# A change to a kernel

A Trainium2 kernel in Tile. Each change is traced through the code before it is run; then its result is given, and at the end why.

## The inputs

From the reference program:

~~~python
D_MODEL = 1024
BATCH = 1
SEQ = 1024
DEPTH = 1
DEC_BATCH = 1
DEC_SEQ = 32
PAST_LEN = 512
CHUNK = 64
D_A = D_MODEL
CONV_A_WIDTH = 31
D_INNER = 2 * D_MODEL
SSM_HEAD_DIM = 64
SSM_HEADS = D_INNER // SSM_HEAD_DIM
SSM_GROUPS = 4
SSM_STATE = 128
CONV_B_WIDTH = 4
D_XBC = D_INNER + 2 * SSM_GROUPS * SSM_STATE
PLE_DIM = 256
IN_SIZES = (D_A, D_A, D_A, D_INNER, D_XBC, SSM_HEADS, D_MODEL, D_MODEL, D_MODEL)
D_IN_TOTAL = sum(IN_SIZES)
DEEPNORM_ALPHA = (2 * DEPTH) ** 0.25
DEEPNORM_BETA = (8 * DEPTH) ** -0.25
LN_EPS = 1e-5
kernel_name = "conformer_mamba2_gated_stream_step"
_first_inputs = setup_inputs
_narrow_inputs = setup_inputs
~~~

The reference program's inputs, by name, type and shape:

~~~text
x_prompt: float32 [1, 1024, 1024]
x_sample: float32 [1, 32, 1024]
cache_conv_a: float32 [1, 1, 30, 1024]
cache_conv_b: float32 [1, 1, 3, 3072]
state_ssm: float32 [1, 1, 32, 64, 128]
p_prompt: float32 [1, 1, 1024, 256]
p_sample: float32 [1, 1, 32, 256]
w_in: float32 [1, 1024, 11296]
b_in: float32 [1, 11296]
conv_a_w: float32 [1, 31, 1024]
conv_a_b: float32 [1, 1024]
norm_a_g: float32 [1, 1024]
norm_a_b: float32 [1, 1024]
w_a_out: float32 [1, 1024, 1024]
conv_b_w: float32 [1, 4, 3072]
conv_b_b: float32 [1, 3072]
dt_bias: float32 [1, 32]
a_log: float32 [1, 32]
d_skip: float32 [1, 32]
gnorm_w: float32 [1, 2048]
w_b_out: float32 [1, 2048, 1024]
w_out: float32 [1, 1024, 1024]
w_ple: float32 [1, 256, 1024]
ln_g: float32 [1, 1024]
ln_b: float32 [1, 1024]
~~~

## The kernel

This version passes the check below. Parts that the changes do not touch are left out, as marked.

~~~python
from collections import deque, defaultdict
import numpy as np
import concourse.bacc as bacc
import concourse.bass as bass
import concourse.tile as tile
from concourse import mybir
from concourse.bass_utils import run_bass_kernel_spmd
F32 = mybir.dt.float32
F32R = mybir.dt.float32r
AF = mybir.ActivationFunctionType
ALU = mybir.AluOpType
P = 128
TP, TS = 1024, 32
NT = TP + TS
GN = NT // 3
GR = [(g * GN, (g + 1) * GN) for g in range(3)]
D = 1024
EPS = 1e-5
ALPHA = 2.0 ** 0.25
KA, KB = 31, 4
LA, LB = KA - 1, KB - 1
WA, WB = NT + LA, NT + LB
O_VAL, O_GLU, O_GATE, O_Z, O_X = 0, 1024, 2048, 3072, 5120
O_B, O_C, O_DT, O_GA, O_GB, O_GP = 7168, 7680, 8192, 8224, 9248, 10272
GATE_OFF = (O_GATE, O_GP, O_GA, O_GB)
G_GATE, G_GA, G_GB = 0, 16, 24
NH = NT // 2
HN = NH // 2
def pair_tiles():
    gate = lambda n: ("gate", n, GATE_OFF[n // 8] + 128 * (n % 8))
# ... lines 31 to 43 stand in the diff
C_BIN = 0
C_CAW = C_BIN + len(TILES)
C_CAB = C_CAW + 8 * KA
# ... lines 47 to 52 left out
C_LNG = C_GNW + 16
C_LNB = C_LNG + 8
C_DT = C_LNB + 8
# ... lines 56 to 63 stand in the diff
        self.free, self.tag, self.stored = [], {}, {}
    def add(self, pool, names, at=0.0):
        self.free.extend((at, pool, n) for n in names)
# ... lines 67 to 80 left out
def emit(nc, tc, I, O, ctx):
    cpool = ctx.enter_context(tc.tile_pool(name="const", bufs=1))
    tpool = ctx.enter_context(tc.tile_pool(name="t", bufs=1))
    dpool = ctx.enter_context(tc.tile_pool(name="scr", bufs=1, space=bass.MemoryType.DRAM))
    cur = [0]
    T, U = Units(cur), Units(cur)
    T.add(tpool, [f"t{i}" for i in range(22)])
    U.add(tpool, [f"u{i}" for i in range(7)])
    guards = [tc.tile_pool(name="x4", bufs=1), tc.tile_pool(name="pw", bufs=1, side="right")]
    xpool, ppw = (g.__enter__() for g in guards)
    psguard = [tc.tile_pool(name="ps0", bufs=1, space=bass.MemoryType.PSUM)]
# ... lines 92 to 96 left out
    def new_psum(name):
        psguard[0].__exit__(None, None, None)
        psguard[0] = tc.tile_pool(name=name, bufs=1, space=bass.MemoryType.PSUM, reuse_waits="tile")
        pspool[0] = psguard[0].__enter__()
    def tget(shape=(P, NT), dtype=F32, name="t"):
        old = lambda x: min(f[0] for f in x.free) if x.free else 1e9
        first = len(T.free) > 0 if cur[0] < S_CL + 12 else old(T) <= old(U)
        return (T if first else U).get(list(shape), dtype, name)
    def tput(*ts):
        for t in ts:
            (T if id(t) in T.tag else U).put(t)
# ... lines 108 to 113 left out
    def tt(out, a, b, op):
        dve[0] += 144 + 1.053 * width(out)
        nc.vector.tensor_tensor(out, a, b, op)
    def stt(out, a, s, b, op0, op1):
        dve[0] += 200 + 1.053 * width(out)
        nc.vector.scalar_tensor_tensor(out, a, s, b, op0, op1)
    def tsc(out, a, s1, s2, op0, op1=None):
# ... lines 121 to 125 left out
    def act(out, a, f=AF.Copy, **kw):
        nc.scalar.activation(out, a, f, **kw)
    def load(dst, src):
        nc.sync.dma_start(dst, src)
    def store(dst, src, *tiles):
        (nc.sync if cur[0] < S_CL else nc.gpsimd).dma_start(dst, src)
        for x in (T, U):
            x.stored.update((id(t), cur[0]) for t in tiles)
        tput(*tiles)
    def mm(out, l, r, start=True, stop=True, more=False):
        nc.tensor.matmul(out, l, r, start=start, stop=stop, skip_group_check=more)
# ... lines 137 to 144 left out
    small = cpool.tile([P, 64], F32, name="small")
# ... lines 146 to 156 left out
    d_gate = dpool.tile([32, P, NT], F32, name="d_gate")
    d_ple = dpool.tile([8, P, NT], F32, name="d_ple")
    d_row = dpool.tile([12, NT], F32, name="d_row")
# ... lines 160 to 165 stand in the diff
    d_expa = dpool.tile([32, NT], F32, name="d_expa")
# ... lines 167 to 173 stand in the diff
        todo[(s, stage)].append((fn, a))
    def run(s, stage):
        lst = todo.pop((s, stage), [])
        for fn, a in lst:
            fn(*a)
    def run_fill(limit):
        while fill and dve[0] < limit:
            it = fill.popleft()
# ... lines 182 to 187 stand in the diff
        if S_WO <= s < S_WO + 2:
            src = d_wo[s - S_WO]
        if src is not None:
            t = wpool.tile([P, 1024], F32, tag="wraw", name=f"wraw{s}", bufs=2)
            load(t, src)
            wraw[s] = t
    def w_split(s):
# ... lines 195 to 197 left out
        hi = wpool.tile([P, 1024], F32R, tag="whi", name=f"whi{s}", bufs=2)
        act(hi, raw)
        lo = wpool.tile([P, 1024], F32R, tag="wlo", name=f"wlo{s}", bufs=2)
        tt(lo, raw, hi[:, :].bitcast(F32), ALU.subtract)
        wsplit[s] = (hi, lo)
    def three(ps, wh, wl, xh, xl, first, last, more=False):
# ... lines 204 to 212 left out
    def slot(s, nm, nk, rhs, evac):
        dve[0] = 0.0
        run(s, "ld0")
        w_load(s + 2)
        run(s, "ld")
        run(s, "st")
        run(s, "d0")
        w_split(s + 1)
        run(s, "a0")
        run(s, "d1")
        ws = wsplit.pop(s)
        if isinstance(ws, list):
            W = lambda q, i: ws[i // 4][q][:, i % 4 * P:i % 4 * P + P]
        else:
            W = lambda q, i: ws[q][:, i * P:i * P + P]
        spread = todo.pop((s, "dx"), [])
        n = 0
        for mi in range(nm):
            for g, (c0, c1) in enumerate(GR):
                ps = psum(bank())
                for k in range(nk):
                    xh, xl = rhs[k]
                    i = mi * nk + k
                    three(ps[:, :GN], W(0, i), W(1, i), xh[:, c0:c1], xl[:, c0:c1], k == 0, k == nk - 1)
                evac(mi, g, ps[:, :GN])
                for fn, a in spread[len(spread) * n // (3 * nm):len(spread) * (n + 1) // (3 * nm)]:
                    fn(*a)
                n += 1
                if n == nm:
                    run(s, "a1")
                elif n == 2 * nm:
                    run(s, "pm")
                    run(s, "a2")
        run(s, "d2")
        run_fill(14200.0 if ("pe", s) in busy else 11000.0)
        run(s, "pe")
        run(s, "end")
    def rows_pe(src):
        ps = psum(5)
        for g, (c0, c1) in enumerate(GR):
            mm(ps[32 * g:32 * g + 32, :GN], ones[:, :32], src[:, c0:c1])
        return ps
    def rows_copy(ps, dst, scale=1.0):
        for g, (c0, c1) in enumerate(GR):
# ... lines 257 to 264 left out
    def rstd_chain(get_v, scale, s, done):
        q = {}
        i = rows[0]
        rows[0] += 2
        o = 11 * 3 * (i // 2 % 2)
        sm = lambda k: root_t[:96, o + RC * k:o + RC * k + RC]
        def stats():
            q["v"] = get_v()
            q["ps"] = rows_pe(q["v"])
        def row():
            rows_copy(q["ps"], q["v"])
        def root():
            act(sm(1), sm(0), AF.Sqrt, bias=epsb[:96], scale=scale)
            tsc(sm(0), sm(0), scale, EPS, ALU.mult, ALU.add)
            nc.vector.reciprocal(sm(1), sm(1))
            newton(sm(1), sm(0), sm(2))
        def move_row():
            store(d_row[i:i + 1, :], q["v"][0:1, :])
            load(sm(0), d_row[i].rearrange("(p c) -> p c", p=96))
            tput(q["v"])
        def move_root():
            store(d_row[i + 1].rearrange("(p c) -> p c", p=96), sm(1))
            done(i + 1)
        at(s + 1, "pm", stats)
        at(s + 1, "a2", row)
        at(s + 1, "end", move_row)
        at(s + 2, "a1", root)
        at(s + 2, "end", move_root)
    H = 32
    X = [(T.get([P, NT], F32R, f"x{k}h"), T.get([P, NT], F32R, f"x{k}l")) for k in range(8)]
    TX = {}
    def tx_get(n, shape=(P, 4, NH)):
        return tuple(xpool.tile(list(shape), F32R, tag=f"{n}{q}", name=f"{n}{q}_{len(shape)}_{shape[1]}", bufs=1) for q in "hl")
# ... lines 298 to 300 left out
    RTAG = {"r11": 1, "r12": 1, "r22": 1, "s1": 1, "s2": 2, "s3": 1}
    def raw_tile(tag, name):
        return ppw.tile([P, 512], F32, tag=tag, name=name, bufs=RTAG[tag])
    def split_tile(j, name):
        return tuple(ppw.tile([P, 512], F32R, tag=f"o{j}{q}", name=f"{name}{q}", bufs=1) for q in "hl")
    def wq_load(i):
        wq.append([raw_tile(("r12", "s1", "r22", "s2")[i], f"wq{i}")])
        load(wq[i][0], I["wp"][i])
    def wq_split(i):
# ... lines 310 to 314 left out
    def p_split(k, g):
        c0, c1 = GR[g]
# ... lines 317 to 319 left out
    for g, (c0, c1) in enumerate(GR):
# ... lines 321 to 323 left out
    R = {}
    def r_quad(i, j):
        R[i, j] = []
        for q in range(2):
            u = tget((P, 2, NH), F32, "xraw")
            k = 4 * i + 2 * q
            load(u, I["xT"][k * P:(k + 2) * P, NH * j:NH * j + NH].rearrange("(k p) c -> p k c", p=P))
            R[i, j].append(u)
    r_quad(0, 0)
    r_quad(0, 1)
    w0 = ppw.tile([P, 8, H], F32, tag="o0h", name="w0", bufs=1)
    wdt = xpool.tile([P, 1024], F32R, tag="t3h", name="wdt", bufs=1)
    wd3 = wdt[:, :].rearrange("p (k c) -> p k c", k=8)
    nc.gpsimd.memset(wd3[:, :, 64:].bitcast(F32), 0.0)
    load(w0, I["wdt"])
    r_quad(1, 0)
    r_quad(1, 1)
    load(par, I["par"])
    wq_load(2)
    wq_load(3)
    def wdt_split():
        act(wd3[:, :, :H], w0)
        tt(wd3[:, :, H:2 * H], w0, wd3[:, :, :H].bitcast(F32), ALU.subtract)
    pr, pw = {}, {}
    PARTS = {"r11": ("11",), "r12": ("12",), "r22": ("22",), "s1": ("21", "22"), "s3": ("21", "11"), "s2": ("11", "21", "22")}
    def pw_src(i, q):
        return I["w1"][2 * i + (q[0] == "2"), :, 512 * (q[1] == "2"):512 * (q[1] == "2") + 512]
# ... lines 351 to 357 stand in the diff
    def pw_hi(i, j, n):
        if i < len(PAIRS):
            pw[i, j] = split_tile(j, f"w{i}_{j}")
            act(pw[i, j][0], pr[i, n])
    def pw_lo(i, j, n):
# ... lines 363 to 403 left out
        src, dst = xq[n]
# ... lines 405 to 414 left out
    def x_sum(n, q):
        r11, r12, r21, r22 = (R[i][q] if i in R else None for i in ((0, 0), (0, 1), (1, 0), (1, 1)))
        if n == "D1":
            tt(r11, r11, r12, ALU.subtract)
        elif n == "T3":
            tt(r12, r22, r12, ALU.subtract)
        elif n == "N2":
            stt(r22, r22, -1.0, r11, ALU.mult, ALU.subtract)
        else:
            stt(r21, r22, -1.0, r21, ALU.mult, ALU.subtract)
    def x_put(i):
        tput(*R.pop(i))
    banks = [3, 4, 5, 6, 7]
    pls = {}
    def ple_group(m, g):
        c0, c1 = GR[g]
        ps = psum(bank())
        wh, wl = wq[m // 2]
# ... lines 433 to 447 stand in the diff
        for g, (c0, c1) in enumerate(GR):
            for j, x in enumerate(X[k]):
                mm(dtps[g][:, :GN], wdt[:, k * P:(k + 1) * P], x[:, c0:c1], k == 0 and j == 0, k == 7 and j == 1)
    NQ = NT // 4
# ... lines 452 to 474 stand in the diff
    def dt2():
        e, t, z2, q = dtt["e"][:, :NQ], dtt["t"][:, :NQ], dtt["t"][:, NQ:2 * NQ], dtt["t"][:, 2 * NQ:3 * NQ]
        tsc(t, e, -1.0, 2.0, ALU.mult, ALU.add)
# ... lines 478 to 487 left out
    def dt3():
        p96, z2, cum = (tget((P, NT), F32, n) for n in ("p96", "dts", "dtc"))
        dtt.update(p96=p96, z2=z2, cum=cum)
# ... lines 491 to 497 left out
    def dt4():
# ... lines 499 to 540 left out
    def dt8b():
# ... lines 542 to 544 left out
    def dt8c():
        load(decb[:, :, :], d_dec[:, :].partition_broadcast(P))
    def dt9():
        p96 = dtt["p96"]
        dtt["ps"] = []
        both = psum("A", (P, 2, 512))
        for half, (a, b) in enumerate(((0, 5), (5, 9))):
# ... lines 552 to 556 left out
            dtt["ps"].append(ps)
        drop("p96")
    def dt10():
        for ps, (a, b) in zip(dtt["ps"], ((0, 5), (5, 9))):
            n = min(b, 8) - a
# ... lines 562 to 576 stand in the diff
    wq_split(0)
    for g in range(3):
        for k in range(2):
            p_split(k, g)
    wq_split(1)
# ... lines 582 to 608 stand in the diff
    for q in range(2):
        t_split("t3", (0, 1), q)
    x_put((0, 1))
    pw_hi(0, 4, "s3")
    pw_lo(0, 4, "s3")
    pw_load(1, "s3")
# ... lines 615 to 621 stand in the diff
        return [[(lambda ps, f=lambda u: u: ps[:, :, :HN], t[:, NH * h_:NH * h_ + NH].rearrange("p (g c) -> p g c", g=2))]
                for h_ in range(2)]
    def padded(t, off, tail):
        a = off + NH
        return [[(lambda ps: ps[:, :, :HN], t[:, off:a].rearrange("p (g c) -> p g c", g=2))],
                [(lambda ps: ps[:, 0, :HN], t[:, a:a + HN]), (lambda ps: ps[:, 1, :HN - TS], t[:, a + HN:off + TP]),
                 (lambda ps: ps[:, 1, HN - TS:HN], t[:, tail:tail + TS])]]
    OPND = (lambda k, q: X[k][q][:, :NH], lambda k, q: X[k][q][:, NH:], lambda k, q: TX["n2"][q][:, k, :],
            lambda k, q: X[4 + k][q][:, :NH], lambda k, q: TX["t3"][q][:, k, :], lambda k, q: X[4 + k][q][:, NH:],
            lambda k, q: TX["t4"][q][:, k, :])
    def pair_slot(s, oa, ob, ba, bb):
        i = s - 1
# ... lines 634 to 645 stand in the diff
            for g in range(2):
                c = slice(g * HN, g * HN + HN)
# ... lines 648 to 657 stand in the diff
                for p_, d in oa[1]:
                    act(d, p_(B), AF.Identity, bias=ba)
            elif j == 4:
                for p_, d in ob[1]:
                    act(d, p_(B), AF.Identity, bias=bb, scale=-1.0)
# ... lines 663 to 665 left out
            if j == 0:
# ... lines 667 to 669 left out
                run(s, "d0")
                run(s, "a0")
                run(s, "d1")
            elif j == 2:
                run(s, "a1")
# ... lines 675 to 682 stand in the diff
                    tt(d, d, e, ALU.subtract)
            elif j == 6:
                for p_, d in oa[1]:
                    tt(d, d, p_(C), ALU.add)
            prep_act(i, j)
# ... lines 688 to 694 stand in the diff
        def __init__(self, ap):
            self.ap = ap
        def __getitem__(self, i):
            return self.ap[i]
    ca, ln = {}, {}
    def conv_a_ready(t, s):
        u, sg = ca[t]
        def gate():
# ... lines 703 to 710 left out
        acc = {}
# ... lines 712 to 722 left out
        def end():
# ... lines 724 to 739 left out
        at(s, "d2", later)
    def ssd_group(g, s0, XS, Bt_, Ct_):
        st = {}
        hT = {}
        pend = {}
# ... lines 745 to 751 stand in the diff
            sl = conv_chunks(i)
            nt = sl.stop - sl.start
            st[i] = {}
            def load_l(i=i, sl=sl, nt=nt):
                L = tget((P, 1024), F32, "L")
# ... lines 757 to 765 left out
            def load_e(i=i, sl=sl, nt=nt):
# ... lines 767 to 770 left out
                src = d_expa[8 * g:8 * g + 8, sl].rearrange("(j u) l -> u j l", u=2)
# ... lines 772 to 781 left out
            def prep(i=i, nt=nt):
                d = st[i]
                pX, pB = d["pX"], d["pB"]
                M = sp.tile([P, 640], F32, tag="M", name=f"M{g}_{i}", bufs=2)
                X = sp.tile([P, 512], F32, tag="X", name=f"X{g}_{i}", bufs=1)
# ... lines 787 to 820 left out
            def update(i=i, sl=sl, nt=nt):
                d = st[i]
                y, S = d["y"], d["S"]
                hc = hcols(i)
                act(hc, S)
                for j in range(4):
                    stt(XS[j][:, sl], XS[j][:, sl], col(C_DSK + 4 * g + j), y[:, j * P:j * P + nt], ALU.mult, ALU.add)
                if i >= 7:
                    at(cur[0] + 1, "st", lambda: store(O["ssm"][i - 7, :, 512 * g:512 * g + 512], hc))
                if i == 8:
                    at(cur[0] + 1, "st", lambda: tput(hT["t"]))
            at(s0 + i, "ld0", load_l)
# ... lines 833 to 839 stand in the diff
            todo[(s0 + i + 1, "pe")].insert(0, (pe_d, ()))
            at(s0 + i + 2, "d0", update)
        at(s0 + 10, "d0", lambda: tput(Bt_[0], Ct_[0]))
    XSs, BCs, sgs, zst = {}, {}, {}, {}
    def piece_copy(dst, off, tail, ps, g, f, **kw):
        c0, c1 = GR[g]
        n = min(c1, TP) - c0
# ... lines 847 to 853 stand in the diff
            act(acc[0], vin[:, 0:WB], AF.Identity, bias=col(C_CBB + ct), scale=col(C_CBW + ct * KB))
        def tap(j):
            stt(acc[0], vin[:, j:j + WB], col(C_CBW + ct * KB + j), acc[0], ALU.mult, ALU.add)
        def out():
# ... lines 858 to 876 stand in the diff
        q = {"z": zt}
        def away():
            store(d_z[4 * g + j], zt, zt)
# ... lines 880 to 907 stand in the diff
        load(cw[m], I["w_out"][m])
    def cw_sum(m):
        o = 0 if m == 0 else 8
# ... lines 911 to 918 left out
    def cw_center(m):
        w3 = cw[m][:, :].rearrange("p (k c) -> p k c", k=8)
        tt(w3, w3, wsum[:, 8:].unsqueeze(2).to_broadcast([P, 8, P]), ALU.subtract)
    def cw_store(m):
        t = cw.pop(m)
        store(d_wo[m], t, t)
    def cb_sum(m, t):
        if m == 0:
            cb["S"] = tget(name="cbS")
# ... lines 928 to 933 stand in the diff
        rows_copy(cb["ps"], cb["S"], 1.0 / D)
    def cb_away():
        store(d_row[10:11, :], cb["S"][0:1, :], cb["S"])
    def cb_back():
        cb["S"] = tget(name="cbS")
        load(cb["S"], d_row[10:11, :].partition_broadcast(P))
    def cb_load(m):
        cb[m] = tget(name="cb")
        load(cb[m], d_base[m])
    def cb_center(m):
        tt(cb[m], cb[m], cb["S"], ALU.subtract)
    def cb_store(m):
        t = cb.pop(m)
# ... lines 947 to 965 stand in the diff
            yrb[k // 4] = tget(name="yrb")
            load(yrb[k // 4], d_row[yrow[k // 4]:yrow[k // 4] + 1, :].partition_broadcast(P))
        yraw[k] = tget(name="yraw")
        load(yraw[k], d_yn[k])
    def y_hi(k):
        rb = yrb[k // 4]
# ... lines 972 to 974 left out
        yq[k // 4].append((tget((P, NT), F32R, f"y{k}h"), tget((P, NT), F32R, f"y{k}l")))
        act(yq[k // 4][k % 4][0], yraw[k])
    def y_lo(k):
        hi, lo = yq[k // 4][k % 4]
# ... lines 979 to 988 stand in the diff
            it = fill.popleft()
            if it is not BREAK:
                it()
    def ca_load(t):
# ... lines 993 to 998 left out
    def ln_center(t):
        tt(cat[t], cat[t], ln["S"], ALU.subtract)
    def ln_square(t):
# ... lines 1002 to 1011 left out
    def ag_load(t):
# ... lines 1013 to 1022 left out
    def u_hi(t):
        us.append((tget((P, NT), F32R, f"u{t}h"), tget((P, NT), F32R, f"u{t}l")))
        act(us[t][0], cat[t])
    def u_lo(t):
        hi, lo = us[t]
        tt(lo, cat[t], hi[:, :].bitcast(F32), ALU.subtract)
        tput(cat[t])
    B = S_OB
    def ln_sum(t):
# ... lines 1032 to 1037 left out
    def ln_rb(i):
        ln["rb"] = tget(name="rb")
        load(ln["rb"], d_row[i:i + 1, :].partition_broadcast(P))
    def ln_away():
        store(d_row[11:12, :], ln["S"][0:1, :], ln["S"])
    def ln_back():
        ln["S"] = tget(name="lnS")
# ... lines 1045 to 1075 stand in the diff
        load(gbs[i], d_gate[src])
    def g_sig(i):
        act(gbs[i], gbs[i], AF.Sigmoid)
# ... lines 1079 to 1090 stand in the diff
        load(wor[m], d_wo[m])
    def wo_split(m):
        hi, lo = tget((P, 1024), F32R, "woh"), tget((P, 1024), F32R, "wol")
        act(hi, wor[m])
        tt(lo, wor[m], hi[:, :].bitcast(F32), ALU.subtract)
# ... lines 1096 to 1104 stand in the diff
        def __getitem__(self, j):
            return XSs[self.base + j]
    BIAS = lambda i: col(C_BIN + i)
    def vin_tile(kind, n):
        vin = tget((P, NT + 2 * LB), F32, "vin")
        ct = n if kind == "xs" else (16 + n if kind == "B" else 20 + n)
        nc.vector.memset(vin[:, :LB], 0.0)
        load(vin[:, LB + TP:2 * LB + TP], I["cache_b"][ct * P:(ct + 1) * P, :])
        if kind != "xs":
            BCs[(kind, n)] = []
        def done(t):
            if kind == "xs":
# ... lines 1117 to 1123 stand in the diff
        load(u[:, LA + TP:2 * LA + TP], I["cache_a"][n * P:(n + 1) * P, :])
        return u
    SSD0 = [S_CL + i for i in (1, 10, 19, 28)]
    def gate_spill(gt, n):
        store(d_gate[n], gt, gt)
    def base_tiles(s, ts, ns):
# ... lines 1130 to 1138 left out
        def mul():
            for t in ts:
                p_ = tmp.pop(0)
                tt(t, t, p_, ALU.mult)
                tput(p_)
        def add():
            for t, m in zip(ts, ns):
                x = tmp.pop(0)
                stt(t, x, ALPHA, t, ALU.mult, ALU.add)
                tput(x)
                cb_sum(m, t)
# ... lines 1150 to 1181 left out
    for i, (ta, tb) in enumerate(PAIRS):
        s = i + 1
        cur[0] = s
        ba, bb = BIAS(2 * i), BIAS(2 * i + 1)
        (kind, n, _), (kb, nb, _) = ta, tb
        if kind == "glu":
            sg = tget(name="sg")
            u = uin_tile(n)
            ca[n] = (u, sg)
# ... lines 1191 to 1200 stand in the diff
                at(s + 1, "st", gate_spill, gb, nb)
        else:
# ... lines 1203 to 1210 stand in the diff
    t2pool = ctx.enter_context(tc.tile_pool(name="t2", bufs=1, reuse_waits="tile"))
    spool = tc.tile_pool(name="ssd", bufs=1, reuse_waits="tile")
    sp = spool.__enter__()
    T.add(t2pool, [f"y{i}" for i in range(3)], cur[0])
# ... lines 1215 to 1220 left out
    for ti, (kind, n, _) in enumerate(CLASSIC):
        s = S_CL + ti
        cur[0] = s
        bias = BIAS(2 * len(PAIRS) + ti)
        if ti == 1:
            guards[1].__exit__(None, None, None)
            t3pool = ctx.enter_context(tc.tile_pool(name="t3", bufs=1, side="right", reuse_waits="tile"))
            T.add(t3pool, [f"z{i}" for i in range(10)], cur[0])
        if kind == "z":
            zt = tget(name="zt")
            def evac(mi, g, ps, zt=zt, bias=bias):
                act(zt[:, GR[g][0]:GR[g][1]], ps, AF.Silu, bias=bias)
            g_ = n // 4
            z_tile(g_, n % 4, zt, max(s + 1, SSD0[g_] + 10 + n % 4 // 2))
        elif kind == "glu":
            sg = sgs[n] = tget(name="sg")
            def evac(mi, g, ps, sg=sg, bias=bias):
                act(sg[:, GR[g][0]:GR[g][1]], ps, AF.Sigmoid, bias=bias)
        elif kind == "val":
            u = uin_tile(n)
            ca[n] = (u, sgs.pop(n))
            def evac(mi, g, ps, u=u, bias=bias):
                piece_copy(u, LA, TP + 2 * LA, ps, g, AF.Identity, bias=bias)
            conv_a_ready(n, s + 1)
        else:
            vin, f = vin_tile(kind, n)
            def evac(mi, g, ps, vin=vin, bias=bias):
                piece_copy(vin, LB, TP + 2 * LB, ps, g, AF.Identity, bias=bias)
            f(s)
            if kind == "xs" and n % 4 == 3:
                g_ = n // 4
                ssd_group(g_, SSD0[g_], Late(4 * g_), BCs[("B", g_)], BCs[("C", g_)])
        slot(s, 1, 8, X, evac)
# ... lines 1254 to 1298 stand in the diff
    TQ = ((0, 268), (268, 536), (536, 800), (800, NT))
    QW = 268
    R = {}
    def r_load(tg):
        c0, c1 = TQ[tg]
# ... lines 1304 to 1315 left out
        ps = psum(b)
# ... lines 1317 to 1326 left out
        act(x, x, AF.Identity, scale=col(C_LNG + m), bias=col(C_LNB + m))
# ... lines 1328 to 1330 left out
        st = [psum(5 + i) for i in range(c)]
# ... lines 1332 to 1355 left out
        c0, c1 = TQ[tg]
# ... lines 1357 to 1389 left out
    tiles = [w[:, :, c:c + P].transpose(1, 0, 2) for _, _, c in TILES]
    w1 = np.stack(tiles).reshape(len(tiles), P, 1024)
    wp = f("w_ple")[0].reshape(2, P, 4, 2, P).transpose(2, 1, 3, 0, 4).reshape(4, P, 512)
    wb = f("w_b_out")[0].reshape(4, 4, P, 4, 2, P).transpose(0, 3, 2, 4, 1, 5).reshape(16, P, 1024)
# ... lines 1394 to 1421 left out
OUTS = {"y": (D, NT), "conv_a": (D, 2, LA), "conv_b": (3072, 2, LB), "ssm": (2, P, 2048)}
def kernel(**inputs):
    from contextlib import ExitStack
    arrays = pack(inputs)
    nc = bacc.Bacc("TRN2", target_bir_lowering=False, num_devices=1, dynamic_dma_scratch_size=1024)
    I = {n: nc.dram_tensor(f"in_{n}", a.shape, mybir.dt.from_np(a.dtype), kind="ExternalInput").ap()
# ... lines 1428 to 1434 stand in the diff
        with tc.manual_schedule():
            emit(nc, tc, I, O, ctx)
    r = run_bass_kernel_spmd(nc, [{f"in_{n}": a for n, a in arrays.items()}], core_ids=[0]).results[0]
    y, ca, cb, ssm = (np.asarray(r[f"out_{n}"]) for n in OUTS)
# ... lines 1439 to 1443 left out
~~~

## The check

Each version is built for the chip and then run in the instruction-level simulator with its race detector on. The run must end, and the outputs must be finite and agree with the reference within bounds. A version can fail by a data race, a semaphore race, a deadlock, NaN or inf, wrong values, a read of memory that it has not written, or a refusal by the build. The simulator fills memory that was never written with NaN and refuses most reads of bytes that still belong to an earlier tile. Tile gives a tile its slot at its first write; tiles of one tag take their slots in the order in which the code first writes them, while other ready work may be reordered; a deadlock over slots is found when the kernel is built.

## Change 1, to the kernel above

~~~diff
--- before.py
+++ after.py
@@ -31,13 +31,15 @@
     G = lambda n: (gate(n), gate(n + 1))
     C = lambda t: (("glu", t, O_GLU + 128 * t), ("val", t, O_VAL + 128 * t))
     X = lambda n: ("xs", n, O_X + 128 * n)
-    return [G(0), G(2), C(0), G(8), G(4), C(1), G(10), G(6), C(2), G(12), G(16), C(3), G(14), G(18), C(4), G(20), G(22), C(5),
-            G(24), G(26), C(6), G(28), G(30), C(7), (("B", 0, O_B), ("C", 0, O_C)), (X(0), X(1)), (X(2), X(3))]
+    Z = lambda n: (("z", n, O_Z + 128 * n), ("z", n + 1, O_Z + 128 * n + 128))
+    return [G(0), G(2), C(0), G(8), G(4), G(10), C(1), G(6), G(12), C(2), Z(14), G(14), C(3), Z(12), G(16), C(4), G(18),
+            C(5), G(20), Z(10), C(6), G(22), C(7), G(24), G(26), G(28), G(30), (("B", 0, O_B), ("C", 0, O_C)),
+            (X(0), X(1)), (X(2), X(3))]
 def slot_tiles():
     z = lambda g: [("z", 4 * g + j, O_Z + 128 * (4 * g + j)) for j in range(4)]
     bcx = lambda g: ([("B", g, O_B + 128 * g), ("C", g, O_C + 128 * g)] +
                      [("xs", 4 * g + j, O_X + 128 * (4 * g + j)) for j in range(4)])
-    return bcx(1) + z(0) + bcx(2) + z(1) + bcx(3) + z(2) + z(3)
+    return z(0)[:2] + bcx(1) + z(0)[2:] + z(1)[:1] + bcx(2) + z(1)[1:] + z(2)[:1] + bcx(3) + z(2)[1:2]
 PAIRS = pair_tiles()
 CLASSIC = slot_tiles()
 TILES = [t for p in PAIRS for t in p] + CLASSIC
@@ -56,8 +58,9 @@
 NPAR = C_DT + 3
 S_CL = 1 + len(PAIRS)
 S_OB = S_CL + len(CLASSIC)
-S_OA = S_OB + 16
-S_WO = S_OA + 8
+S_OA = S_OB + 12
+S_Q3 = S_OA + 8
+S_WO = S_Q3 + 4
 class Units:
     def __init__(self, clock):
         self.clock, self.n = clock, 0
@@ -160,6 +163,7 @@
     d_wo = dpool.tile([8, P, 1024], F32, name="d_wo")
     d_base = dpool.tile([8, P, NT], F32, name="d_base")
     d_yn = dpool.tile([16, P, NT], F32, name="d_yn")
+    d_cbs = dpool.tile([P, NT], F32, name="d_cbs")
     d_z = dpool.tile([16, P, NT], F32, name="d_z")
     d_ca = dpool.tile([8, P, NT], F32, name="d_ca")
     d_accp = dpool.tile([32, NT], F32, name="d_accp")
@@ -167,7 +171,6 @@
     d_dec = dpool.tile([32, 9], F32, name="d_dec")
     todo = defaultdict(list)
     busy = set()
-    heavy = set()
     fill = deque()
     BREAK = object()
     def at(s, stage, fn, *a):
@@ -182,6 +185,7 @@
             if it is BREAK:
                 break
             it()
+    DT9 = 6
     wraw, wsplit = {}, {}
     def w_load(s):
         src = I["w_src"].get(s)
@@ -351,7 +355,7 @@
     def pw_load(i, n):
         if i < len(PAIRS):
             t = pr[i, n] = raw_tile(n, f"{n}_{i}")
-            nc.gpsimd.dma_start(t, pw_src(i, PARTS[n][0]))
+            (nc.gpsimd if cur[0] else nc.sync).dma_start(t, pw_src(i, PARTS[n][0]))
     def pw_add(i, n, k):
         if i < len(PAIRS):
             nc.gpsimd.dma_start(pr[i, n], pw_src(i, (PARTS[n] + ("12",))[k]), accum_op=ALU.add)
@@ -433,15 +437,15 @@
         for k in range(2):
             w = slice((m % 2 * 2 + k) * P, (m % 2 * 2 + k) * P + P)
             three(ps[:, :GN], wh[:, w], wl[:, w], ph[:, k, c0:c1], pl_[:, k, c0:c1], k == 0, k == 1)
-        if g == 0 and m in (0, 2, 4, 7):
-            both = xpool.tile([P, 2, NT], F32, tag={0: "n2l", 2: "t3l", 4: "t3h", 7: "t3l"}[m], name=f"pl{m}", bufs=1)
+        if g == 0 and m in (0, 2, 4):
+            both = xpool.tile([P, 2, NT], F32, tag={0: "n2l", 2: "t3l", 4: "t3h"}[m], name=f"pl{m}", bufs=1)
             pls[m], pls[m + 1] = both[:, 0, :], both[:, 1, :]
-        if g == 0 and m == 6:
+        if g == 0 and m > 5:
             pls[m] = U.get([P, NT], F32, "pl")
         act(pls[m][:, c0:c1], ps[:, :GN])
         if g == 2:
             load(d_ple[m], pls[m])
-            if m == 6:
+            if m > 5:
                 U.put(pls[m])
     dtps = [psum(g) for g in range(3)]
     def dt_products(k):
@@ -452,23 +456,24 @@
     dtt = {}
     def drop(*names):
         tput(*(dtt.pop(n) for n in names))
+    def dt0():
+        t1, e = (tget((P, NT), F32, f"dt{i}") for i in range(2))
+        dtt.update(e=e, t1=t1)
+        for g, (c0, c1) in enumerate(GR):
+            act(t1[:H, c0:c1], dtps[g][H:2 * H, :GN])
+            act(e[:H, c0:c1], dtps[g][:H, :GN])
     def dt1():
-        v, t1, e, t = (tget((P, NT), F32, f"dt{i}") for i in range(4))
-        dtt.update(v=v, t=t, e=e, t1=t1)
+        v, t = (tget((P, NT), F32, f"dt{i}") for i in range(2, 4))
+        dtt.update(v=v, t=t)
+        t1, e = dtt["t1"], dtt["e"]
         tt(small[:H, 40:41], col(C_DT, 1, H), col(C_DT + 1, 1, H), ALU.add)
         act(small[:H, 41:42], col(C_DT + 2, 1, H), AF.Sigmoid)
         act(small[:H, 42:43], col(C_DT + 2, 1, H), AF.Sigmoid, scale=-1.0)
         nc.vector.reciprocal(small[:H, 42:43], small[:H, 42:43])
         tt(small[:H, 41:42], small[:H, 41:42], small[:H, 42:43], ALU.mult)
-        for g, (c0, c1) in enumerate(GR):
-            act(t1[:H, c0:c1], dtps[g][H:2 * H, :GN])
-            a = c0
-            while a < c1:
-                q = a // NQ
-                b = min(c1, (q + 1) * NQ)
-                stt(v[H * q:H * q + H, a - q * NQ:b - q * NQ], dtps[g][:H, a - c0:b - c0], small[:H, 40:41],
-                    t1[:H, a:b], ALU.add, ALU.add)
-                a = b
+        for q in range(4):
+            stt(v[H * q:H * q + H, :NQ], e[:H, q * NQ:(q + 1) * NQ], small[:H, 40:41],
+                t1[:H, q * NQ:(q + 1) * NQ], ALU.add, ALU.add)
         act(t[:, :NQ], v[:, :NQ], AF.Abs)
         act(e[:, :NQ], t[:, :NQ], AF.Sigmoid, scale=-1.0)
         act(v[:, :NQ], v[:, :NQ], AF.Relu)
@@ -562,15 +567,15 @@
             act(tk[:, a:a + n, :], ps[:, :n * 96].rearrange("p (c h) -> p c h", c=n))
             if b == 9:
                 act(tk[:TS, 8, :], ps[:TS, n * 96:n * 96 + 96])
-    for sl_, stage, fn in ((1, "a0", dt2), (1, "a1", dt3), (1, "d2", dt4), (2, "d0", dt5), (2, "d1", dt6), (2, "a1", dt7),
-                           (2, "d2", dt7b), (3, "a0", dt8), (3, "end", dt8b), (4, "end", dt8c), (4, "pe", dt9), (5, "a0", dt10)):
+    for sl_, stage, fn in ((2, "d0", dt1), (3, "d0", dt2), (3, "a1", dt3), (3, "a2", dt4), (4, "d0", dt5), (4, "d1", dt6), (4, "a1", dt7),
+                           (4, "d2", dt7b), (5, "a0", dt8), (5, "end", dt8b), (6, "end", dt8c), (DT9, "pe", dt9), (7, "a0", dt10)):
         at(sl_, stage, fn)
     work = deque()
     def step(n):
         for _ in range(min(n, len(work))):
             f, *a = work.popleft()
             f(*a)
-    for n in ("r11", "s1", "s2", "r12", "s3"):
+    for n in ("r11", "s1", "s2", "s3", "r12"):
         pw_load(0, n)
     for n, k in (("s1", 1), ("s2", 1), ("s3", 1), ("s2", 2)):
         pw_add(0, n, k)
@@ -582,27 +587,36 @@
     xs4 = lambda n: [(x_split, n, k) for k in range(4)]
     xs2 = lambda n: [(x_sum, n, q) for q in range(2)]
     ts2 = lambda n, q: [(t_split, n, q, i) for i in range(2)]
-    work.extend(xs4("B11") + xs4("B12") + xs2("D1") + [(wdt_split,)] + xs4("B21") + xs4("B22") + [(wq_split, 2), (wq_split, 3)])
+    w_ = lambda j, n: [(pw_hi, 0, j, n), (pw_lo, 0, j, n)]
+    work.extend(xs4("B11") + [(wdt_split,)] + xs4("B12") + xs2("D1") + [(wq_split, 2)] + xs4("B21"))
     for m in range(4):
         for g in range(3):
             ple_group(m, g)
             step(2)
     U.put(*praw)
     step(len(work))
+    for k in range(4):
+        dt_products(k)
+    work.extend(xs4("B22") + [(wq_split, 3)] + xs4("D1") + xs2("T3") + w_(0, "r11") + [(pw_load, 1, "r11")] + xs2("N2"))
+    for m in range(4, 6):
+        for g in range(3):
+            ple_group(m, g)
+            step(2)
+    step(len(work))
     pw_load(0, "r22")
-    work.extend(xs2("T3") + xs2("N2") + ts2("n2", (1, 1)) + [(pw_hi, 0, 0, "r11"), (pw_lo, 0, 0, "r11")])
-    step(len(work))
-    for k in range(8):
+    for k in range(4, 8):
         dt_products(k)
-    work.extend(xs4("D1") + [(dt1,), (pw_load, 1, "r11"), (pw_hi, 0, 1, "s1"), (pw_lo, 0, 1, "s1"), (pw_load, 1, "s1"), (pw_load, 1, "s2"), (pw_hi, 0, 2, "s2"),
-                             (pw_lo, 0, 2, "s2"), (pw_add, 0, "s2", 3), (pw_add, 1, "s1", 1), (pw_add, 1, "s2", 1)] + xs2("T4"))
-    for m in range(4, 8):
+    dt0()
+    work.extend(w_(1, "s1") + [(pw_load, 1, "s1")] + ts2("n2", (1, 1)) + w_(2, "s2") + [(pw_add, 0, "s2", 3)])
+    for m in range(6, 8):
         for g in range(3):
             ple_group(m, g)
             step(1)
     step(len(work))
+    pw_load(1, "s2")
     x_put((0, 0))
-    x_put((1, 1))
+    pw_add(1, "s1", 1)
+    pw_add(1, "s2", 1)
     pw_hi(0, 3, "r12")
     pw_lo(0, 3, "r12")
     pw_load(1, "r12")
@@ -615,7 +629,9 @@
     pw_add(1, "s2", 2)
     pw_add(1, "s3", 1)
     for q in range(2):
+        x_sum("T4", q)
         t_split("t4", (1, 0), q)
+    x_put((1, 1))
     x_put((1, 0))
     new_psum("ps1")
     def plain(t):
@@ -634,12 +650,13 @@
         dve[0] = 0.0
         bank2 = lambda b: psum(b, (P, 2, 512))
         q5 = ob[0][0][1]
+        upon = s not in (1, DT9 + 1)
         for j in range(7):
             if j == 0:
                 B = bank2(f"B{i % 2}")
             elif j == 1:
                 C = bank2("C")
-            elif j == 3:
+            if j == (0 if upon else 3):
                 A = bank2("A")
             ps = A if j == 3 else C if j in (1, 5) else B
             wh, wl = pw.pop((i, j))
@@ -648,10 +665,15 @@
                 for k in range(4):
                     w = slice(k * P, k * P + P)
                     three(ps[:, g, :HN], wh[:, w], wl[:, w], OPND[j](k, 0)[:, c], OPND[j](k, 1)[:, c],
-                          k == 0 and j in (0, 1, 3), k == 3, j in (2, 4, 5, 6))
-            if j == 0:
+                          k == 0 and (j < 2 or j == 3 and not upon), k == 3, j > 1)
+            if j == 0 and upon:
+                act(A[:, :, :HN], B[:, :, :HN])
+            elif j == 0:
                 for p_, d in oa[0]:
                     act(d, p_(B), AF.Identity, bias=ba)
+            elif j == 3 and upon:
+                for p_, d in oa[0]:
+                    act(d, p_(A), AF.Identity, bias=ba)
             elif j == 1:
                 act(q5, C[:, :, :HN])
             elif j == 2:
@@ -675,8 +697,9 @@
             elif j == 4:
                 run(s, "pm")
                 run(s, "a2")
-                for p_, d in oa[0]:
-                    tt(d, d, p_(A), ALU.add)
+                if not upon:
+                    for p_, d in oa[0]:
+                        tt(d, d, p_(A), ALU.add)
             elif j == 5:
                 for p_, d in ob[1]:
                     e = p_(FakePs(q5))
@@ -688,7 +711,7 @@
             prep_dve(i, j)
             if j == 5:
                 run(s, "d2")
-            run_fill(2820.0 * (j + 1) - 300.0 - (8000.0 if j < 5 and s in heavy else 0.0))
+            run_fill(2820.0 * (j + 1) - 300.0)
         run(s, "pe")
         run(s, "end")
     class FakePs:
@@ -745,7 +768,7 @@
         def first():
             hT["t"] = tget((P, 1024), F32, "hT")
             load(hT["t"][:, 512:], I["ssm"][:, 512 * g:512 * g + 512])
-        at(s0, "ld", first)
+        at(s0 + 1, "ld", first)
         def hcols(i):
             return hT["t"][:, 512:] if i == 8 else hT["t"][:, :512]
         for i in range(9):
@@ -833,7 +856,7 @@
             at(s0 + i, "a2", decay)
             at(s0 + i, "pe", pe_a)
             busy.add(("pe", s0 + i))
-            at(s0 + i + 1, "ld", load_e)
+            at(s0 + i, "ld", load_e)
             at(s0 + i + 1, "a0", prep)
             at(s0 + i + 1, "a1", pe_o)
             at(s0 + i + 1, "a2", carry)
@@ -847,7 +870,7 @@
         act(dst[:, off + c0:off + c0 + n], ps[:, :n], f, **kw)
         if c1 > TP:
             act(dst[:, tail:tail + TS], ps[:, n:], f, **kw)
-    def conv_b(ct, vin, s, done):
+    def conv_b(ct, vin, s, done, stage="d2"):
         acc = {}
         def tap0():
             acc[0] = tget((P, WB), F32, "cb")
@@ -858,19 +881,17 @@
             store(O["conv_b"][ct * P:(ct + 1) * P, 0, :], vin[:, TP:TP + LB])
             store(O["conv_b"][ct * P:(ct + 1) * P, 1, :], vin[:, NT + LB:NT + 2 * LB], vin)
         def silu():
-            t = tget(name="cbo")
-            act(t[:, :TP], acc[0][:, :TP], AF.Silu)
-            act(t[:, TP:], acc[0][:, WB - TS:], AF.Silu)
-            tput(acc[0])
+            t = acc[0]
+            act(t[:, :TP], t[:, :TP], AF.Silu)
+            act(t[:, TP:NT], t[:, WB - TS:], AF.Silu)
             done(t)
         at(s + 1, "a0", tap0)
-        heavy.add(s + 1)
         def taps():
             for j in range(1, KB):
                 tap(j)
-                if j < KB - 1 and fill and fill[0] is not BREAK and dve[0] < (7000.0 if cur[0] < 10 else 9000.0):
+                if stage == "d2" and j < KB - 1 and fill and fill[0] is not BREAK and dve[0] < 9000.0:
                     fill.popleft()()
-        at(s + 1, "d2", taps)
+        at(s + 1, stage, taps)
         at(s + 2, "st", out)
         todo[(s + 2, "a0")].insert(0, (silu, ()))
     def z_tile(g, j, zt, s):
@@ -880,28 +901,32 @@
         def back():
             q["z"] = tget(name="zt")
             load(q["z"], d_z[4 * g + j])
+        def late_silu():
+            act(q["z"], q["z"], AF.Silu)
         if s - cur[0] > 4:
             at(cur[0] + 1, "st", away)
-            at(s - 1, "ld", back)
+            at(s, "ld", back)
+        if cur[0] < S_CL:
+            at(s, "a1", late_silu)
         def gate():
-            x = XSs[4 * g + j]
+            x = XSs[4 * g + j][:, :NT]
             tt(x, x, q["z"], ALU.mult)
         def square():
-            act(q["z"], XSs[4 * g + j], AF.Square)
+            act(q["z"], XSs[4 * g + j][:, :NT], AF.Square)
         def add():
             if j == 0:
                 zst[g] = q["z"]
             else:
                 tt(zst[g], zst[g], q["z"], ALU.add)
                 tput(q["z"])
-        at(s, "d1", gate)
+        at(s, "pm", gate)
         at(s, "a2", square)
         at(s + 1, "d1", add)
         def spill():
-            store(d_yn[4 * g + j], XSs[4 * g + j], XSs[4 * g + j])
+            store(d_yn[4 * g + j], XSs[4 * g + j][:, :NT], XSs[4 * g + j])
         at(s + 1, "st", spill)
         if j == 3:
-            rstd_chain(lambda: zst[g], 1.0 / 512, s + 1, lambda i: yrow.update({g: i}))
+            rstd_chain(lambda: zst[g], 1.0 / 512, s, lambda i: yrow.update({g: i}))
     cw, cb = {}, {}
     def cw_load(m):
         cw[m] = tget((P, 1024), F32, "cw")
@@ -928,6 +953,11 @@
             act(cb["S"], t)
         else:
             tt(cb["S"], cb["S"], t, ALU.add)
+    def cb_wait():
+        store(d_cbs, cb["S"], cb["S"])
+    def cb_again():
+        cb["S"] = tget(name="cbS")
+        load(cb["S"], d_cbs)
     def cb_mean_pe():
         cb["ps"] = rows_pe(cb["S"])
     def cb_mean():
@@ -947,19 +977,22 @@
         store(d_base[m], t, t)
         if m == 7:
             tput(cb["S"])
-    at(S_CL + 1, "pe", cb_mean_pe)
-    at(S_CL + 2, "a0", cb_mean)
-    at(S_CL + 3, "st", cb_away)
-    at(S_OA - 2, "ld", cb_back)
+    at(max(i + 1 for i, p in enumerate(PAIRS) if p[0][0] == "gate" and 8 <= p[0][1] < 16) + 3, "st", cb_wait)
+    at(S_CL + 2, "ld", cb_again)
+    at(S_CL + 3, "pe", cb_mean_pe)
+    at(S_CL + 4, "a0", cb_mean)
+    at(S_CL + 4, "a1", cb_away)
+    at(S_CL + 5, "ld", cb_back)
     for i, m in enumerate((2, 3, 0, 1, 4, 5, 6, 7)):
-        at(3, "ld" if i < 4 else "a1", cw_load, i)
-        at(3, "d1" if i < 4 else "d2", cw_sum, i)
-        at(S_OA - 2 + i, "ld", cw_load, m)
-        at(S_OA - 1 + i, "d2", cw_center, m)
-        at(S_OA + i, "st", cw_store, m)
-        at(S_OA - 2 + i, "ld", cb_load, i)
-        at(S_OA - 1 + i, "d2", cb_center, i)
-        at(S_OA + i, "st", cb_store, i)
+        at(1 + i // 4, "ld", cw_load, i)
+        at(1 + i // 4, "d2", cw_sum, i)
+        c = S_CL + 1 + i // 2
+        at(c, "ld", cw_load, m)
+        at(c, "d2", cw_center, m)
+        at(c + 1, "st", cw_store, m)
+        at(c + 5, "ld", cb_load, i)
+        at(c + 5, "d2", cb_center, i)
+        at(c + 6, "st", cb_store, i)
     yq, yraw, yrb, yrow = defaultdict(list), {}, {}, {}
     def y_load(k):
         if k % 4 == 0:
@@ -979,10 +1012,12 @@
         tt(lo, yraw[k], hi[:, :].bitcast(F32), ALU.subtract)
         tput(yraw.pop(k))
     for k in range(16):
-        s = S_OB - 2 + k // 2 if k < 4 else S_OB + k - 4 if k < 12 else S_OB + 10 + (k - 12) // 2
-        at(s - 1, "ld", y_load, k)
-        at(s, "a0" if k < 12 else "a1", y_hi, k)
-        at(s, "a1" if k < 12 else "a2", y_lo, k)
+        s = S_OB - 2 + k // 2 if k < 4 else S_OB + k - 4 if k < 8 else S_OB + k // 2 + 2 if k < 12 else S_Q3 + (k - 12) // 2 - 2
+        late = k < 5 or 8 <= k < 12
+        at(s if late else s - 1, "ld", y_load, k)
+        last = k == 3 or 8 <= k < 12
+        at(s, "a2" if last else "a1" if late else "a0", y_hi, k)
+        at(s, "d2" if last else "a2" if late else "a1", y_lo, k)
     cat, ag, us = [None] * 8, {}, []
     def ca_flush():
         while fill:
@@ -1045,31 +1080,32 @@
         load(ln["S"], d_row[11:12, :].partition_broadcast(P))
     def ca_away(t):
         store(d_ca[t], cat[t], cat[t])
-    A0 = B - 17
-    at(A0 - 1, "d2", ca_flush)
+    A0 = S_CL + 6
+    at(S_CL + 3, "d2", ca_flush)
     at(A0 + 1, "pe", ln_mean_pe)
     at(A0 + 2, "a0", ln_mean)
     at(A0 + 2, "a1", ln_away)
-    at(A0 + 3, "ld", ln_back)
+    at(A0 + 5, "ld", ln_back)
     for t in range(8):
-        at(A0 - 1 + t // 4, "ld", ca_load, t)
-        at(A0 + t // 4, "d1", ln_sum, t)
-        c = A0 + 4 + t
-        at(c - 1, "ld", ca_load, t)
-        at(c, "d1", ln_center, t)
-        at(c, "a1", ln_square, t)
+        at(A0 - 3 + t // 2, "ld", ca_load, t)
+        at(A0 - 2 + t // 2, "d1", ln_sum, t)
+        c = A0 + 6 + t
+        at(c, "ld", ca_load, t)
+        at(c, "pm", ln_center, t)
+        at(c, "a2", ln_square, t)
         at(c + 1, "st", ca_away, t)
         todo[(c + 1, "d1")].insert(0, (ln_var, (t,)))
-        at(B + 6 + t, "ld", ca_load, t)
-        at(B + 6 + t, "ld", ag_load, t)
-        at(B + 7 + t, "d1", u_scale, t)
-        at(B + 7 + t, "a1", u_act, t)
-        at(B + 8 + t, "d1", u_mul, t)
-        at(B + 8 + t, "a1", u_hi, t)
-        at(B + 8 + t, "dx", u_lo, t)
-    at(A0 + 12, "st", lambda: tput(ln["S"]))
-    rstd_chain(lambda: ln["V"], 1.0 / D, A0 + 12, lambda i: at(B + 5, "ld", ln_rb, i))
-    at(B + 15, "d0", lambda: tput(ln["rb"]))
+        c = B + (3, 4, 8, 9, 9, 10, 10, 11)[t]
+        at(c - 1, "ld", ca_load, t)
+        at(c - 1, "ld", ag_load, t)
+        at(c, "d1", u_scale, t)
+        at(c, "a1", u_act, t)
+        at(c, "pm", u_mul, t)
+        at(c, "a2", u_hi, t)
+        at(c, "d2", u_lo, t)
+    at(A0 + 14, "st", lambda: tput(ln["S"]))
+    rstd_chain(lambda: ln["V"], 1.0 / D, A0 + 14, lambda i: at(B + 2, "ld", ln_rb, i))
+    at(B + 12, "d0", lambda: tput(ln["rb"]))
     accs, gbs = [None] * 8, {}
     def g_load(i, src):
         gbs[i] = tget(name="gs")
@@ -1079,12 +1115,16 @@
     def gb_mul(m):
         tt(accs[m], accs[m], gbs[m], ALU.mult)
         tput(gbs.pop(m))
+    def gate3(s, m):
+        at(s - 1, "ld", g_load, m, G_GB + m)
+        at(s, "a0", g_sig, m)
     for m in range(8):
         at(S_OA + m - 1, "ld", g_load, m, G_GB + m)
         at(S_OA + m, "a0", g_sig, m)
         at(S_OA + m, "d1", gb_mul, m)
         at(S_OA + m - 1, "ld", g_load, 8 + m, G_GA + m)
         at(S_OA + m, "a0", g_sig, 8 + m)
+        gate3(S_Q3 + m // 2, m)
     wor, wos = {}, {}
     def wo_load(m):
         wor[m] = tget((P, 1024), F32, "wor")
@@ -1096,9 +1136,9 @@
         tput(wor.pop(m))
         wos[m] = (hi, lo)
     for m in (2, 3):
-        at(S_OA + 2 + m, "ld", wo_load, m)
-        at(S_OA + 3 + m, "a1", wo_split, m)
-    at(S_OA + 7, "ld", wo_load, 4)
+        at(S_WO - 6 + m, "ld", wo_load, m)
+        at(S_WO - 5 + m, "a1", wo_split, m)
+    at(S_WO - 1, "ld", wo_load, 4)
     class Late:
         def __init__(self, base):
             self.base = base
@@ -1117,7 +1157,7 @@
                 XSs[n] = t
             else:
                 BCs[(kind, n)].append(t)
-        return vin, lambda s: conv_b(ct, vin, s, done)
+        return vin, lambda s, *a: conv_b(ct, vin, s, done, *a)
     def uin_tile(n):
         u = U.get([P, NT + 2 * LA], F32, "uin")
         nc.vector.memset(u[:, :LA], 0.0)
@@ -1191,10 +1231,13 @@
             oa, ob = plain(sg), padded(u, LA, TP + 2 * LA)
             at(s + 1, "a0", lambda sg=sg: act(sg, sg, AF.Sigmoid))
             conv_a_ready(n, s + 1)
-        elif kind == "gate":
+        elif kind in ("gate", "z"):
             ga, gb = tget(name="ga"), tget(name="gb")
             oa, ob = plain(ga), plain(gb)
-            if 8 <= n < 16:
+            if kind == "z":
+                for z_, m in ((ga, n), (gb, nb)):
+                    z_tile(m // 4, m % 4, z_, SSD0[m // 4] + (12 if m > 11 else 10) + m % 4 // 2)
+            elif 8 <= n < 16:
                 base_tiles(s, (ga, gb), (n - 8, nb - 8))
             else:
                 at(s + 1, "st", gate_spill, ga, n)
@@ -1203,8 +1246,9 @@
             va, fa = vin_tile(kind, n)
             vb, fb = vin_tile(kb, nb)
             oa, ob = padded(va, LB, TP + 2 * LB), padded(vb, LB, TP + 2 * LB)
-            fa(s)
-            fb(s)
+            last = s == len(PAIRS)
+            fa(s, *(() if last else ("a1",)))
+            fb(s, *(() if last else ("a2",)))
         pair_slot(s, oa, ob, ba, bb)
     guards[0].__exit__(None, None, None)
     wpool = ctx.enter_context(tc.tile_pool(name="w", bufs=2, reuse_waits="tile"))
@@ -1254,45 +1298,53 @@
     for x in X:
         tput(*x)
     mg = []
-    for s in range(S_OB, S_OA):
+    for s in range(S_OB, S_WO):
         if s == SSD0[3] + 12:
             spool.__exit__(None, None, None)
             x2pool = ctx.enter_context(tc.tile_pool(name="x2", bufs=1, reuse_waits="tile"))
-            T.add(x2pool, [f"x{i}" for i in range(2)], cur[0])
+            T.add(x2pool, [f"x{i}" for i in range(2)], s)
             banks[:] = [0, 1, 2, 3, 4]
         cur[0] = s
-        q, mp = divmod(s - S_OB, 4)
-        def evac(mi, g, ps, q=q, mp=mp, s=s):
+        if S_OA <= s < S_Q3:
+            def evac(mi, g, ps, m=s - S_OA):
+                c0, c1 = GR[g]
+                a, b = accs[m][:, c0:c1], gbs[8 + m][:, c0:c1]
+                tt(b, b, ps, ALU.mult)
+                tt(a, a, b, ALU.add)
+                if g == 2:
+                    tput(gbs.pop(8 + m))
+            slot(s, 1, 8, us, evac)
+            if s == S_Q3 - 1:
+                for x in us:
+                    tput(*x)
+            continue
+        q, mp = divmod(s - S_OB if s < S_OA else s - S_Q3 + 12, 4)
+        def evac(mi, g, ps, q=q, mp=mp):
             m = 2 * mp + mi
             c0, c1 = GR[g]
             if q == 0:
                 if g == 0:
                     accs[m] = tget(name="acc")
                 act(accs[m][:, c0:c1], ps)
-            else:
-                tt(accs[m][:, c0:c1], accs[m][:, c0:c1], ps, ALU.add)
+                return
+            a = accs[m][:, c0:c1]
+            if q < 3:
+                tt(a, a, ps, ALU.add)
+                return
+            b = gbs[m][:, c0:c1]
+            tt(b, b, ps, ALU.mult)
+            tt(a, a, b, ALU.add)
+            if g == 0:
+                mg.append((tget((P, NT), F32R, f"m{m}h"), tget((P, NT), F32R, f"m{m}l")))
+            hi, lo = mg[m]
+            act(hi[:, c0:c1], a)
+            tt(lo[:, c0:c1], a, hi[:, c0:c1].bitcast(F32), ALU.subtract)
+            if g == 2:
+                tput(gbs.pop(m), accs[m])
         slot(s, 2, 4, yq[q], evac)
         if mp == 3:
             for x in yq.pop(q):
                 tput(*x)
-    for s in range(S_OA, S_WO):
-        cur[0] = s
-        m = s - S_OA
-        def evac(mi, g, ps, m=m):
-            c0, c1 = GR[g]
-            if g == 0:
-                mg.append((tget((P, NT), F32R, f"m{m}h"), tget((P, NT), F32R, f"m{m}l")))
-            hi, lo = mg[m]
-            a, b = accs[m][:, c0:c1], gbs[8 + m][:, c0:c1]
-            tt(b, b, ps, ALU.mult)
-            tt(a, a, b, ALU.add)
-            act(hi[:, c0:c1], a)
-            tt(lo[:, c0:c1], a, hi[:, c0:c1].bitcast(F32), ALU.subtract)
-            if g == 2:
-                tput(gbs.pop(8 + m), accs[m])
-        slot(s, 1, 8, us, evac)
-    for x in us:
-        tput(*x)
     wos[0] = wsplit.pop(S_WO)
     w_split(S_WO + 1)
     wos[1] = wsplit.pop(S_WO + 1)
@@ -1428,7 +1480,7 @@
          for n, a in arrays.items()}
     O = {n: nc.dram_tensor(f"out_{n}", list(s), F32, kind="ExternalOutput").ap() for n, s in OUTS.items()}
     src = {S_CL + i: I["w1"][2 * len(PAIRS) + i] for i in range(len(CLASSIC))}
-    src.update({S_OB + i: I["wb"][i] for i in range(16)})
+    src.update({(S_OB if i < 12 else S_Q3 - 12) + i: I["wb"][i] for i in range(16)})
     src.update({S_OA + i: I["wa"][i] for i in range(8)})
     I["w_src"], I["w_out"] = src, I["wo"]
     with tile.TileContext(nc) as tc, ExitStack() as ctx:
~~~

### Trace

1. The hunks, in order.
   - Tile lists: pair tiles gain Z pairs, and the classic list is cut and reordered.
   - S_OA becomes S_OB + 12. S_Q3 is new, and S_WO follows it.
   - d_cbs is a new DRAM scratch tile. `heavy` goes and DT9 = 6 comes.
   - The first `pw_load` calls move to the sync queue.
   - `ple_group`: pls[6] and pls[7] are U units. Tags n2l, t3l and t3h serve m = 0, 2, 4.
   - `dt0` is split from `dt1`, and the dt stages move to slots 2 to 7.
   - Prologue: the work lists, ple groups and dt products are interleaved anew.
   - T4 sums and the (1,1) release move.
   - `pair_slot`: PSUM A is seeded from B by ScalarE, and j = 3 adds onto it.
   - SSD: `first` and `load_e` move.
   - conv_b works in place and takes a stage argument. z_tile has a late silu and a new reload time.
   - cw, cb, ca, ln, u and y timings move.
   - gate3 is added, and the loop S_OB..S_WO is merged, with the quarter q = 3 after `us`.
   - The w_src map follows.

2. Tile lists, counted. G covers 0,2,4,...,30, which is 16 pairs. C gives 8, Z gives Z(14), Z(12) and Z(10), and then come B/C and two X pairs: 30 in all. The classic z list is z(0) four, z(1) four, z(2)[:1] and z(2)[1:2], so z 0..9. Pairs carry 10..15. All 16 appear once, and C_BIN and S_CL derive from the lengths. The count closes.

3. PSUM A in `pair_slot`. Does j = 3 without a start flag add to the ScalarE seed? `upon = s not in (1, DT9 + 1)`.
   - Slot 1: j = 3 runs with `k == 0 and (... or j == 3 and not upon)`, so a start write covers columns 0..263 of both banks and sets their bits.
   - Slot 2: `act(A[:, :, :HN], B[:, :, :HN])` writes the seed. ScalarE leaves the bits alone, as the Trainium skill's PSUM page says, and the bits are set, so j = 3 accumulates.
   - Slot 6 ends with `dt9` writing other data through tag "A". Slot 7 is excluded from `upon`, so it starts afresh. Slot 8 onward finds the bits set.
   - The result `A + ba` is B after j = 0 plus j = 3, the same sum as the old add. Closed.

4. `dt0` and `dt1`. `dt0` copies dtps into t1 and e on partitions 0..31 before `new_psum("ps1")`. `dt1` then reads `e[:H, q * NQ:(q + 1) * NQ]` for q = 0..3, which is 4 x 264 = 1056 columns, all written. Both tensor inputs start at partition 0 in SBUF. `act(e[:, :NQ], ...)` comes after those reads. Closed.

5. Prologue, tag by tag in xpool with bufs=1. Which tiles carry t3h? `wdt = xpool.tile([P, 1024], F32R, tag="t3h", name="wdt", bufs=1)`, and in `ple_group` at m = 4, g = 0, `both = xpool.tile([P, 2, NT], F32, tag={0: "n2l", 2: "t3l", 4: "t3h"}[m], ...)`; by `tx_get` the first tile of the t3 split has this tag too, later in the code. They share one slot. wdt is first written by the GpSimd memset, `wdt_split` fills it, and every `dt_products(k)` reads it: `mm(dtps[g][:, :GN], wdt[:, k * P:(k + 1) * P], ...)`.
   - Before the change, the order is `for k in range(8): dt_products(k)` and then `for m in range(4, 8)`. The last read of wdt precedes the first write of pl4 in the code.
   - After it, the order is `for k in range(4): dt_products(k)`, then `for m in range(4, 6): ... ple_group(m, g)`, then `for k in range(4, 8): dt_products(k)`. pl4 is first written by `act(pls[m][:, c0:c1], ps[:, :GN])` at m = 4, g = 0, while wdt still has the reads of k = 4..7 ahead.

6. Does something let wdt go early? A slot is released after all the accessors of its tile. The twelve weight reads positions k = 4..7, g = 0..2 (two matmuls each) are accessors. So the ScalarE write of pl4 waits for the TensorE matmuls of `dt_products(7)`.

7. Can TensorE reach those matmuls without that write? `banks = [3, 4, 5, 6, 7]` gives five PSUM banks for ple groups, and m = 4, 5 issue six groups. The first group's bank is freed only by the very `act` that waits. The sixth group, m = 5, g = 2, reuses that bank, so its matmuls wait for it. `dt_products(4)` stands behind the sixth group on TensorE, whose matmuls `with tc.manual_schedule():` keeps in the order written. The rotation inside `bank()` is left out; with five names, no rotation gives six groups six banks. The cycle is: pl4's write, wdt's release, `dt_products(7)`, sixth ple group, evacuation of an earlier group, which on ScalarE stands at or behind pl4's write.

8. Is there a second way round through data? `dt_products(4..7)` read X[4..7], and `xs4("B22")` and `xs4("D1")` are stepped after `ple_group(4, 0)`. `tc.manual_schedule()` keeps ScalarE's instructions in the order written too, so any split activation issued there sits behind the blocked `act`. The body of `x_split` is left out, so this only adds weight; step 7 holds without it. Reordering other ready work does not help here, since `tc.manual_schedule()` fixes the order on each engine.

9. The other tags. n2l: pl0 (m = 0, 1) is finished before `ts2("n2", (1, 1))`, which runs after m = 5. t3l: pl2 is stored before the t3 split. o0h: w0 is read by `wdt_split` in the first work list, before `w_(0, "r11")` takes that tag. `pls[6]` is put back before `pls[7]` is taken from U. These close; t3h alone is crossed.

10. Later hunks, briefly. `cb_wait` stores cbS to d_cbs and `cb_again` loads it at S_CL + 2, before `cb_mean_pe` at S_CL + 3. gbs[m] is popped by `gb_mul` at S_OA + m, before gate3 reloads it at S_Q3 + m // 2 - 1 or later (m = 7: S_OA + 7 against S_Q3 + 2). conv_b's silu copies columns WB-32..WB-1 = 1027..1058 onto 1024..1055 in place; these ranges overlap within one activation, an ascending copy with sources 3 above destinations, and `tput` of XSs happens once, at `spill`. None of these is met before the prologue.

11. Forecast. The crossed slot t3h is certain on every schedule and lies in the prologue: pl4 needs wdt gone, and wdt's last readers stand behind pl4's evacuation. The build's slot check should find the cycle, so a deadlock is expected ahead of any numerical question.

Verdict before the run: it deadlocks (chance of passing: 4 in 100).

### Result

The version deadlocked.

~~~text
DeadlockException: Deadlock detected!
Tile pl4_361 (needed by I-362, InstActivation from kernel.py::130) is waiting for a slot of tag 't3h' of pool 'x4' (bufs=1); all of that tag's slots are held by wdt_143.
Tile ps21_417 (needed by I-418, InstMatmult from kernel.py::139) is waiting for a slot of tag 'b5' of pool 'ps0' (bufs=1); all of that tag's slots are held by ps16_354.
If the tiles on a line above must be live at the same time, raise bufs= for their tag or give some of them another tag.
  line 1486, in kernel: with tile.TileContext(nc) as tc, ExitStack() as ctx:
~~~

## Trying a fix

Steps 5 to 7 found this fault. In the message pl4_361 is the tile of `ple_group(4, 0)`, which waits for 't3h' held by wdt_143; ps21_417, on tag 'b5' held by ps16_354, is likely the sixth group's bank wait. A repair has to give pl4 a tag with no later readers in front: 't3l', free once pl2 and pl3 are stored.

~~~diff
--- before.py
+++ after.py
@@ -439,5 +439,5 @@
             three(ps[:, :GN], wh[:, w], wl[:, w], ph[:, k, c0:c1], pl_[:, k, c0:c1], k == 0, k == 1)
         if g == 0 and m in (0, 2, 4):
-            both = xpool.tile([P, 2, NT], F32, tag={0: "n2l", 2: "t3l", 4: "t3h"}[m], name=f"pl{m}", bufs=1)
+            both = xpool.tile([P, 2, NT], F32, tag={0: "n2l", 2: "t3l", 4: "t3l"}[m], name=f"pl{m}", bufs=1)
             pls[m], pls[m + 1] = both[:, 0, :], both[:, 1, :]
         if g == 0 and m > 5:
~~~

The write of pl4 now waits only for the stores of pl2 and pl3, both issued before `ple_group(4, 0)`, and wdt keeps 't3h' through `dt_products(7)`. The t3 split comes after the stores of pl4 and pl5, so no wait points forward, and no space is added. The risk is a second fault hidden so far, in the many moved stages or in unit counts, several of which rest on left-out lines. Chance of passing: 77 in 100.

The patched version passed the check.

The run confirms that moving pl4 to `t3l` removes the deadlock, and the check's numerical comparison passes; the patched version was not run on a chip. The patch cures the fault and keeps the new interleaving. Another tag is not the only repair, although the text before the run says that a repair has to give pl4 one: an order with all eight `dt_products` before the groups of m = 4, as before the change, has no such cycle, but it gives up that interleaving. It gives up one overlap: pl4's first write now waits for the stores of pl2 and pl3. `n2l` is another candidate, untried: its n2 split is queued after m = 5. The bank reading was a guess about the left-out `bank()`. The pass does not prove each moved stage separately.

## Why change 1 failed

A slot passes on only after all accessors of the tile that holds it. That is Tile's rule; the message shows who holds the slot, not when it is released. A reader of the old tile must therefore not stand behind work that needs the new tile's first write. Before the change, all eight `dt_products` preceded the groups of m = 4, so that write had only earlier reads to wait for.

On a chip. The build stops while the instructions are being ordered, so no program exists and nothing reaches a chip.

The trace in hindsight. The forecast was right, and steps 5 to 7 decided it. One clause is false: step 2 says that C_BIN derives from the lengths, but the code sets `C_BIN = 0`; it is `C_CAW = C_BIN + len(TILES)` that follows the count. The deadlock does not rest on it. Step 8 leaned on the left-out `x_split`, and step 7 named the left-out `bank()`; the message shows a matmul waiting for a bank, as step 7 expected. The patched version passed with the order of the groups and products unchanged, so sharing `t3h` was the necessary link.

To carry over. When a reordering moves readers of a tile past the first write of a later tile that needs its slot, check whether those readers wait on that very write, directly or through other work, such as an in-order engine's queue or another tile's slot.
